# A change to a kernel

A Trainium2 kernel in raw Bass. Each change is traced through the code before it is run; then its result is given, and at the end why.

## The inputs

From the reference program:

~~~python
D_MODEL = 1024
BATCH = 1
SEQ = 256
DEPTH = 1
DEC_BATCH = 8
DEC_SEQ = 1
PAST_LEN = 2048
PAGE_SIZE = 128
POOL_WIDTH = 1024
POOL_WINDOWS = (2, 4, 8, 16)
POOL_GROUPS = len(POOL_WINDOWS)
POOL_GROUP_WIDTH = POOL_WIDTH // POOL_GROUPS
POOL_BUF = max(POOL_WINDOWS) - 1
RET_HEADS = 4
RET_QK_DIM = D_MODEL // RET_HEADS
RET_V_DIM = 2 * D_MODEL // RET_HEADS
RET_QK_WIDTH = RET_HEADS * RET_QK_DIM
RET_V_WIDTH = RET_HEADS * RET_V_DIM
RET_CHUNK = 128
ROPE_BASE = 10000.0
IN_SIZES = (POOL_WIDTH, RET_QK_WIDTH, RET_QK_WIDTH, RET_V_WIDTH, RET_V_WIDTH, D_MODEL, D_MODEL)
IN_WIDTH = sum(IN_SIZES)
IN_SPLITS = tuple(int(s) for s in np.cumsum(IN_SIZES)[:-1])
N_EXPERTS = 32
TOP_K = 4
D_EXPERT = D_MODEL
SWIGLU_LIMIT = 7.0
SWIGLU_ALPHA = 1.702
N_MOD = 6
EPS = 1e-6
kernel_name = "pool_retention_moe_adaln_decode_step"
_drawn_inputs = setup_inputs
def setup_inputs(seed: int = 0) -> dict:
    key = jax.random.key(seed)
    ks = jax.random.split(key, 24)
    f32 = jnp.float32
    D, E, F = D_MODEL, N_EXPERTS, D_EXPERT
    def nrm(k, shape, scale):
        return jax.random.normal(k, shape, f32) * scale
    return {
        "x_prompt": nrm(ks[0], (BATCH, SEQ, D), 1.0),
        "x_sample": nrm(ks[1], (DEC_BATCH, DEC_SEQ, D), 1.0),
        "c_prompt": nrm(ks[2], (BATCH, D), 1.0),
        "c_sample": nrm(ks[3], (DEC_BATCH, D), 1.0),
        "state_pool": nrm(ks[4], (DEPTH, DEC_BATCH, POOL_BUF, POOL_WIDTH), 1.0),
        "state_ret": nrm(ks[5], (DEPTH, DEC_BATCH, RET_HEADS, RET_QK_DIM, RET_V_DIM), 1.0),
        "w_ada": nrm(ks[6], (DEPTH, D, N_MOD * D), 0.5 * D ** -0.5),
        "b_ada": nrm(ks[7], (DEPTH, N_MOD * D), 0.02),
        "norm1_g": 1.0 + nrm(ks[8], (DEPTH, D), 0.1),
        "w_in": nrm(ks[9], (DEPTH, D, IN_WIDTH), D ** -0.5),
        "w_pool": nrm(ks[10], (DEPTH, POOL_GROUPS, POOL_GROUP_WIDTH, POOL_GROUP_WIDTH), POOL_GROUP_WIDTH ** -0.5),
        "pool_scale": 1.0 + nrm(ks[11], (DEPTH, POOL_WIDTH), 0.1),
        "w_up_pool": nrm(ks[12], (DEPTH, POOL_WIDTH, D), POOL_WIDTH ** -0.5),
        "w_up_ret": nrm(ks[13], (DEPTH, RET_V_WIDTH, D), RET_V_WIDTH ** -0.5),
        "w_out": nrm(ks[14], (DEPTH, D, D), D ** -0.5),
        "norm2_g": 1.0 + nrm(ks[15], (DEPTH, D), 0.1),
        "w_router": nrm(ks[16], (DEPTH, D, E), D ** -0.5),
        "b_router": nrm(ks[17], (DEPTH, E), 0.01),
        "w_expert_in": nrm(ks[18], (DEPTH, E, D, 2 * F), D ** -0.5),
        "b_expert_in": nrm(ks[19], (DEPTH, E, 2 * F), 0.01),
        "w_expert_out": nrm(ks[20], (DEPTH, E, F, D), F ** -0.5),
        "b_expert_out": nrm(ks[21], (DEPTH, E, D), 0.01),
        "final_norm_g": 1.0 + nrm(ks[22], (D,), 0.1),
    }
def setup_inputs(seed=0):
    import zlib
    import numpy as np
    out = dict(_drawn_inputs(seed))
    spreads = {}
    factors = {'pool_scale': 2.763, 'b_router': 7.716, 'b_expert_in': 29.991, 'b_expert_out': 36.611}
    for name, (base, spread) in spreads.items():
        noise = np.random.default_rng([zlib.crc32(name.encode()), seed]).standard_normal(out[name].shape)
        drawn = base * np.exp(spread * noise) if base else spread * noise
        out[name] = __import__('jax').numpy.asarray(drawn.astype(out[name].dtype))
    for name, factor in factors.items():
        out[name] = (out[name] * factor).astype(out[name].dtype)
    return out
~~~

## The kernel

This version passes the check below. Parts that the changes do not touch are left out, as marked.

~~~python
from contextlib import ExitStack
import numpy as np
import concourse.bass as bass
from concourse import mybir
F32 = mybir.dt.float32
F32R = mybir.dt.float32r
BF16 = mybir.dt.bfloat16
U32 = mybir.dt.uint32
I32 = mybir.dt.int32
ALU = mybir.AluOpType
ACT = mybir.ActivationFunctionType
AX = mybir.AxisListType.X
P = 128
D = 1024
KC = D // P
TP, TS = 256, 8
T = TP + TS
NB = 1 + TS
COL = 512
HEADS, QK, VD = 4, 256, 512
# ... lines 21 to 25 left out
E = 32
TOPK = 4
# ... lines 28 to 34 left out
IN_ORDER = (0, 1, 4, 5, 2, 3, 6, 7, 8, 9, 10, 11, 12, 13, 14, 15, 16, 17)
PLAIN = 10
STATES = 12
SPOTS = 4
V_TURNED = (4, 7, 5, 6)
RING = 3
# ... lines 41 to 44 left out
SLOTS = 32
SIDES = P // SLOTS
QUARTER = D // SIDES
OVERS = 8
ITEMS = E + T * TOPK // SLOTS
SLOT_STEPS = 2
CHUNKS = 6
GAMMA = [float(np.exp(np.log(np.float32(1) - np.float32(2) ** np.float32(-5 - h)))) for h in range(HEADS)]
TILES = [(0, P), (P, P), (TP, TS)]
# ... lines 54 to 82 left out
    put("iota", np.tile(np.arange(P), (P, 1)))
# ... lines 84 to 88 left out
    put("over", np.tile(SLOTS * np.arange(1, OVERS + 1), (P, 1)))
# ... lines 90 to 93 left out
def trunk_kernel(nc, x_prompt, x_sample, c_prompt, c_sample, state_pool, state_ret, w_ada, b_ada, norm1_g, w_in,
# ... lines 95 to 100 left out
    with ctx:
# ... lines 102 to 106 left out
        def new(name, shape, dt=F32):
            t = at(name, shape, top[0], dt)
            top[0] += size(shape, dt)
            return t
# ... lines 111 to 123 left out
        ring = [new(f"ring{s}", [P, KC, COL]) for s in range(RING)]
# ... lines 125 to 156 left out
        vslot = at("vslot", [P, KC, COL], v_at)
        o_rows = at("o_rows", [TS, HEADS * VD], v_at + 16384)
        o_rs = at("o_rs", [P, HEADS, T], v_at + 16384)
        mod_stage = [at("mod_stage0", [P, COL], work)] + [at(f"mod_stage{b}", [P, COL], s_stage_at + 2048 * (b - 1)) for b in (1, 2)]
        b_rows = [at(f"b_rows{b}", [P, COL], misc + 2048 * b) for b in range(2)]
        kdec = at("kdec", [P, 2, D], misc)
        o_sq = [at(f"o_sq{b}", [P, 4, T], misc + b * size([P, 4, T])) for b in range(2)]
# ... lines 164 to 170 stand in the diff
        bsplit_out = new("bsplit_out", [96, D], BF16)
        assert top[0] <= work + (G0 + 16) * T * 4
        top[0] = work + (G0 + 16) * T * 4
        xs = at("xs", [P, KC, T], top[0])
        xg = new("xg", [P, QUARTER])
# ... lines 176 to 178 left out
        act = new("act", [2 * SLOTS, COL])
# ... lines 180 to 186 left out
        sh_rows = new("sh_rows", [P, D])
        sh_sample = new("sh_sample", [TS, D])
# ... lines 189 to 191 left out
        rows = new("rows", [P, 3, D])
        assert top[0] <= v_at + 12544
        top[0] = v_at + 12544
        over_n = new("over_n", [E, OVERS])
        item_n = new("item_n", [E, 1])
        item_nb = new("item_nb", [E, P])
        cum_i = new("cum_i", [P, E], I32)
        item_due = new("item_due", [E, ITEMS + 1])
# ... lines 200 to 218 left out
        slots_u = new("slots_u", [P, ITEMS + 1], U32)
        slots_w = new("slots_w", [P, ITEMS + 1])
# ... lines 221 to 224 left out
        wk = new("wk", [P, 3, TOPK])
        wsum = new("wsum", [P, 3])
        rstd3 = new("rstd3", [P, 3])
# ... lines 228 to 233 stand in the diff
        b_part = at("b_part", [96, D], work + G0 * T * 4)
        b_half = at("b_half", [96, D], work + G0 * T * 4 + size([96, D]), BF16)
        y_out = [at(f"y_out{t}", [P, D], rows_at + 4096 * t) for t in range(3)]
        y_in = [at(f"y_in{t}", [P, D], ring_at + 4096 * t) for t in range(3)]
        y_sq = [at(f"y_sq{t}", [P, D], ring_at + 12288 + 4096 * t) for t in range(3)]
        ps = ctx.enter_context(nc.psum_tensor("ps", [P, 8, 512], F32))
        def const(name, rows=P):
            a, w = CONST[name]
            return ct[0:rows, a:a + w]
        ident = const("ident")
        ones = const("ones")
        def over(ap, n):
# ... lines 246 to 248 left out
        def sem(name):
            return ctx.enter_context(nc.semaphore(name))
# ... lines 251 to 256 left out
        loaded = [sem(f"loaded{s}") for s in range(RING)]
# ... lines 258 to 284 left out
        dve_step = sem("dve_step")
        x1_turned, x1_copied = sem("x1_turned"), sem("x1_copied")
        route_in, bias_in, mask_sum = sem("route_in"), sem("bias_in"), sem("mask_sum")
        routes_ready, exp_in, exp_out, ranked = sem("routes_ready"), sem("exp_in"), sem("exp_out"), sem("ranked")
        rows_biased, rows_kept, rows_back, shift_routed, sw_ready = sem("rows_biased"), sem("rows_kept"), sem("rows_back"), sem("shift_routed"), sem("sw_ready")
# ... lines 290 to 292 left out
        lt_ready, lt_turned, rstd3_ready = sem("lt_ready"), sem("lt_turned"), sem("rstd3_ready")
        rows_ready = sem("rows_ready")
        bias_split = sem("bias_split")
        counted, items_summed, dues_ready, dues_summed, xg_taken = sem("counted"), sem("items_summed"), sem("dues_ready"), sem("dues_summed"), sem("xg_taken")
        moe_loaded = [sem(f"moe_loaded{s}") for s in range(CHUNKS)]
        chunk_used = [sem(f"chunk_used{s}") for s in range(CHUNKS)]
        picked_ready, slots_ready, slots_taken = sem("picked_ready"), sem("slots_ready"), sem("slots_taken")
        bias_sel_ready, xg_ready, xg_turned, xgT_ready = sem("bias_sel_ready"), sem("xg_ready"), sem("xg_turned"), sem("xgT_ready")
# ... lines 301 to 309 stand in the diff
        for n in range(ADA_FIRST, ADA_CHUNKS):
            order += [("in", n - ADA_FIRST), ("ada", n)]
        shared = len(order)
        order += [("in", p) for p in range(ADA_CHUNKS - ADA_FIRST, IN_BLOCKS)]
        def slot_of(i):
            return i % RING if i < shared else 2 - i % 2
        def nth_of(i):
            return sum(slot_of(m) == slot_of(i) for m in range(i + 1))
        slot_loads = [sum(slot_of(m) == s for m in range(len(order))) for s in range(RING)]
# ... lines 319 to 331 left out
        def _(sp):
            def columns(w, c):
                return w.rearrange("(k p) n -> p k n", p=P)[:, :, c * COL:(c + 1) * COL]
            def fetch(i):
# ... lines 336 to 346 left out
                else:
                    sp.dma_start(ring[s][:], columns(w_in[0], IN_ORDER[n])).then_inc(loaded[s], 16)
# ... lines 349 to 371 left out
            for p in range(PLAIN + 4, IN_BLOCKS):
                first = (2, 6, 10, 14)[p - PLAIN - 4]
# ... lines 374 to 394 left out
            up(ring[2][:], loaded[2], w_out[0], 0)
            sp.wait_ge(up_ready, 3 * 7 + 1)
            up(ring[1][:], loaded[1], w_out[0], 1)
            def expert(e, j):
                if j < 4:
                    src = w_expert_in[0, e, 2 * P * j:2 * P * (j + 1)].rearrange("(p a) n -> p (a n)", a=2)
                else:
                    src = w_expert_out[0, e, COL * (j - 4):COL * (j - 3)].rearrange("(p a) n -> p (a n)", a=4)
# ... lines 403 to 414 stand in the diff
                due = sp.value_load(cum_i[0:1, e - 1:e], min_val=1, max_val=ITEMS)
                for j in range(CHUNKS):
# ... lines 417 to 427 stand in the diff
                sp.wait_ge(y_ready, t + 1)
                dst = y_prompt[0, t0:t0 + n] if t < 2 else y_sample[:, 0]
# ... lines 430 to 437 left out
        def _(pe):
# ... lines 439 to 454 left out
            def sum_squares(base):
                for k in range(KC):
                    pe.wait_ge(sq_ready, base + k + 1)
                    nc.tensor.matmul(ps[:, 6, 0:T], ones, sq[:, k % 2, :], start=(k == 0), stop=(k == KC - 1)).then_inc(sq_summed, 1)
# ... lines 459 to 504 left out
            def values_turned(first, end):
                for g in range(first, end):
# ... lines 507 to 518 left out
                    bank = V_TURNED[g % 4] if g < 9 else (5, 6, 4)[g - 9]
# ... lines 520 to 533 left out
            def retained(h, half):
# ... lines 535 to 538 left out
                for c in (2 * half, 2 * half + 1):
# ... lines 540 to 542 left out
                    cols = slice(h * VD + c * P, h * VD + (c + 1) * P)
# ... lines 544 to 714 left out
            pe.wait_ge(rows_back, 48)
            pe.wait_ge(rb_taken, 1)
            def scaled_turned(k):
# ... lines 718 to 721 left out
                nc.tensor.matmul(ps[E:2 * E, 6, 0:T], ones[:, 0:E], sq[:, k % 2, :], start=(k == 0), stop=(k == KC - 1)).then_inc(xs_used, 1)
# ... lines 723 to 728 left out
            for j in range(2):
                s = 2 - j
                pe.wait_ge(loaded[s], 16 * (slot_loads[s] + 2))
                for m in range(4):
# ... lines 733 to 735 left out
                    for k in range(KC):
                        mm = nc.tensor.matmul(ps[:, 4 + n % 2, 0:T], ring[s][:, k, m * P:(m + 1) * P], mergedT[:, k, :], start=(k == 0), stop=(k == KC - 1))
# ... lines 738 to 740 left out
            scaled_turned(KC - 1)
            pe.wait_ge(lt_ready, 1)
# ... lines 743 to 766 stand in the diff
                    t0, n = TILES[t]
                    if g >= 3:
                        pe.wait_ge(x1_copied, g - 2)
                    for k in range(4):
                        mm = turn(ps[0:n, (1, 6, 7)[g % 3], k * P:(k + 1) * P], xT[:, 4 * half + k, t0:t0 + n])
                    mm.then_inc(x1_turned, 1)
# ... lines 773 to 780 stand in the diff
                mm.then_inc(xg_ready, 1)
            def pick(q, e):
# ... lines 783 to 787 left out
            def turn_gathered(q):
                pe.wait_ge(xg_taken, q + 1)
# ... lines 790 to 794 left out
            def biases(q):
                pe.wait_ge(bias_sel_ready, q + 1)
                pe.wait_ge(hidden_taken, 2 * q + 2)
                for g in range(SIDES):
                    nc.tensor.matmul(side(0, g), bias_sel[:], bsplit[:, g * COL:(g + 1) * COL], start=True, stop=False)
            def hidden(j, e):
                pe.wait_ge(moe_loaded[j], e * 16 + 16)
                w = moe_ring[j][:].rearrange("p k n -> p (k n)").rearrange("p (a n) -> p a n", a=2)
                for a in range(2):
                    for g in range(SIDES):
                        mm = nc.tensor.matmul(side(0, g), xgT[:, a, j * SLOTS:(j + 1) * SLOTS], w[:, a, g * COL:(g + 1) * COL],
                                              start=False, stop=(j == 3 and a == 1))
# ... lines 807 to 813 stand in the diff
            def outward(q, e, final=False):
                pe.wait_ge(out_bias_ready, q + 1)
                pe.wait_ge(eo_taken, q + 1)
                for g in range(SIDES):
                    nc.tensor.matmul(side(2, g)[:, 0:QUARTER], bias_out[:], bsplit_out[:, g * QUARTER:(g + 1) * QUARTER], start=True, stop=False)
                pe.wait_ge(act_taken, q + 1)
                for h in range(2):
# ... lines 821 to 823 left out
                    w = moe_ring[4 + h][:].rearrange("p k n -> p (k n)").rearrange("p (a n) -> p a n", a=4)
                    for a in range(4):
                        for g in range(SIDES):
                            mm = nc.tensor.matmul(side(2, g)[:, 0:QUARTER], actT[:, a, h * SLOTS:(h + 1) * SLOTS], w[:, a, g * QUARTER:(g + 1) * QUARTER],
# ... lines 828 to 846 stand in the diff
                before = pe.value_load(item_i[0:1, bass.ds(q - 1, 1)], min_val=0, max_val=E - 1)
                e = pe.value_load(item_i[0:1, bass.ds(q, 1)], min_val=0, max_val=E - 1)
# ... lines 849 to 851 left out
                hidden(0, e)
                turn_hidden(q - 1)
                hidden(1, e)
# ... lines 855 to 861 left out
            last = pe.value_load(item_i[0:1, bass.ds(items - 1, 1)], min_val=0, max_val=E - 1)
# ... lines 863 to 872 left out
        def _(act_e):
# ... lines 874 to 893 left out
            def modulate(h, scale, shift0, count):
                act_e.wait_ge(normed, count)
                for k in range(KC):
                    nc.scalar.activation(h[:, k, 0:TP], h[:, k, 0:TP], ACT.Identity, bias=modT[:, shift0 + k, 0:1],
                                         scale=scale[:, k, 0:1]).then_inc(h_ready, 1)
# ... lines 899 to 906 left out
            def take_keys():
                act_e.wait_ge(late_const, 16)
                for g in range(4):
                    t, hp = g // 2, g % 2
                    act_e.wait_ge(k_turned, g + 1)
                    for h in (2 * hp, 2 * hp + 1):
                        nc.scalar.activation(kdec[:, t, h * QK:(h + 1) * QK], ps[:, V_TURNED[g], (h % 2) * QK:(h % 2 + 1) * QK], ACT.Copy,
                                             scale=const("kdecay")[:, t * HEADS + h:t * HEADS + h + 1]).then_inc(k_copied, 1)
            def take_values(first, end):
                for g in range(first, end):
                    c4, t = g // 3, g % 3
                    n = TILES[t][1]
                    bank = V_TURNED[g % 4] if g < 9 else (5, 6, 4)[g - 9]
                    act_e.wait_ge(v_turned, g + 1)
                    nc.scalar.copy(vtok[0:n, t, c4 * COL:(c4 + 1) * COL], ps[0:n, bank, :]).then_inc(v_copied, 1)
# ... lines 922 to 925 left out
            def make_outer(n):
# ... lines 927 to 930 left out
                for c in range(2):
                    nc.scalar.activation(outer[:, n % 2, c, :], ps[:, 4 + n % 2, :], ACT.Copy,
                                         scale=projT[:, K0 + 2 * h + c, TP + b:TP + b + 1]).then_inc(outer_ready, 1)
            def take_mixed(n):
# ... lines 935 to 937 left out
                nc.scalar.activation(projT[:, Q0 + n, :], ps[:, 6, 0:T], ACT.Copy, scale=vecT[:, 64 + n:65 + n]).then_inc(mix_taken, 1)
# ... lines 939 to 944 left out
            for p in range(IN_BLOCKS):
                first = 4 * IN_ORDER[p]
# ... lines 947 to 953 left out
                for j in range(4):
                    if p < PLAIN and j % 2 == 0:
                        act_e.wait_ge(in_ready, 4 * p + j + 1)
                        nc.scalar.copy(projT[:, first + j, :], ps[:, j, 0:T]).then_inc(even_taken, 1)
                    elif p >= PLAIN:
                        act_e.wait_ge(in_ready, 4 * p + j + 1)
                        nc.scalar.activation(projT[:, first + j, :], ps[:, j, 0:T], ACT.Silu if p < PLAIN + 4 else ACT.Sigmoid).then_inc(gate_taken, 1)
# ... lines 961 to 989 left out
            for k in range(KC):
                act_e.wait_ge(x1_ready, k + 1)
                if k >= 2:
                    act_e.wait_ge(xs_used, k - 1)
                nc.scalar.activation(xs[:, k, 0:TP], xT[:, k, 0:TP], ACT.Copy, scale=scale2[:, k, 0:1]).then_inc(xs_ready, 1)
# ... lines 995 to 1000 stand in the diff
            def take_gathered(q):
                act_e.wait_ge(xg_turned, q + 1)
                nc.scalar.copy(xgT[:].rearrange("p a s -> p (a s)"), ps[:, 3, 0:2 * P]).then_inc(xgT_ready, 1)
            def squash(q):
# ... lines 1005 to 1007 left out
                act_e.sem_inc(hidden_taken, 1)
                take_gathered(q + 1)
                act_e.wait_ge(glu_ready, q + 1)
                nc.scalar.activation(glu_s[:], glu_g[:], ACT.Sigmoid, scale=ALPHA).then_inc(sig_ready, 1)
# ... lines 1012 to 1023 left out
            def take_rows(first, end):
                for g in range(first, end):
# ... lines 1026 to 1028 left out
                    nc.scalar.copy(x1_rows[0:n, t, half * COL:(half + 1) * COL], ps[0:n, (1, 6, 7)[g % 3], :]).then_inc(x1_copied, 1)
# ... lines 1030 to 1049 left out
            nc.scalar.activation(rstd3[:], rstd3[:], ACT.Sqrt).then_inc(std_ready, 1)
# ... lines 1051 to 1057 left out
        def _(dve):
            done = [0]
            def step(ins):
                done[0] += 1
                ins.then_inc(dve_step, 1)
                dve.wait_ge(dve_step, done[0])
            tt, ts, stt, cp = nc.vector.tensor_tensor, nc.vector.tensor_scalar, nc.vector.scalar_tensor_tensor, nc.vector.tensor_copy
            step(nc.vector.memset(cT[:], 0.0))
            dve.wait_ge(c_turned, 1)
            cp(cT[:, :, 0:NB], ps[:, 7, 0:KC * NB].rearrange("p (k n) -> p k n", n=NB)).then_inc(c_copied, 1)
            dve.wait_ge(vec_turned, 1)
            cp(vecT[:], ps[:, 6, 0:72]).then_inc(vec_copied, 1)
            def norm(h, base):
                dve.wait_ge(sq_summed, base + KC)
                ts(rstd[:], ps[:, 6, 0:T], 1.0 / D, EPS, ALU.mult, ALU.add).then_inc(var_ready, 1)
# ... lines 1073 to 1075 left out
            def modulate_samples(h, scale, shift0):
                step(tt(h[:, :, TP:T], h[:, :, TP:T], scale[:, :, 1:NB], ALU.mult))
                tt(h[:, :, TP:T], h[:, :, TP:T], modT[:, shift0:shift0 + KC, 1:NB], ALU.add).then_inc(samples_ready, 1)
# ... lines 1079 to 1081 left out
            def stage_rows(b, ready):
                dve.wait_ge(ada_ready, ready)
                if b == 0:
                    cp(mod_stage[b][:], ps[:, 4 + b, :]).then_inc(ada_staged, 1)
                else:
                    dve.wait_ge(rows_biased, 16 * 8)
                    tt(mod_stage[b][:], ps[:, 4 + b, :], b_rows[b - 1][:], ALU.add).then_inc(ada_staged, 1)
            def take_columns(b):
# ... lines 1090 to 1092 left out
                if b == 0:
                    tt(mod, turned, vecT[:, 0:16].rearrange("p (g j) -> p g j", j=4).unsqueeze(3).broadcast_to([P, 4, 4, NB]), ALU.add).then_inc(mod_ready, 1)
                else:
                    cp(mod, turned).then_inc(mod_ready, 1)
# ... lines 1097 to 1099 left out
            stt(scale1[:], modT[:, 8:16, :], 1.0, each(vecT[:, 48:56], NB), ALU.add, ALU.mult).then_inc(normed, 1)
            dve.wait_ge(normed, 1)
            modulate_samples(hT, scale1, 0)
            def take_block(p, j):
                dve.wait_ge(in_ready, 4 * p + j + 1)
                cp(projT[:, 4 * IN_ORDER[p] + j, :], ps[:, j, 0:T]).then_inc(odd_taken, 1)
            def rotate(first, scale):
# ... lines 1107 to 1109 left out
                stt(rot_a[:], x2, scale, sin, ALU.mult, ALU.mult).then_inc(dve_step, 1)
                stt(rot_b[:], x1, scale, sin, ALU.mult, ALU.mult).then_inc(dve_step, 1)
                done[0] += 2
                dve.wait_ge(dve_step, done[0])
                stt(x1, x1, scale, cos, ALU.mult, ALU.mult).then_inc(dve_step, 1)
                stt(x2, x2, scale, cos, ALU.mult, ALU.mult).then_inc(dve_step, 1)
# ... lines 1116 to 1118 left out
                tt(x2, x2, rot_b[:], ALU.add).then_inc(dve_step, 1)
                done[0] += 2
                dve.wait_ge(dve_step, done[0])
                dve.sem_inc(rotated, 1)
# ... lines 1123 to 1136 left out
            tt(q_mask[:],
               projT[:, Q0:Q0 + KC, TP:T].unsqueeze(3).broadcast_to([P, KC, TS, TS]),
               const("eye8").rearrange("p (a b) -> p a b", b=TS).unsqueeze(1).broadcast_to([P, KC, TS, TS]), ALU.mult).then_inc(mask_ready, 1)
# ... lines 1140 to 1144 left out
            dve.sem_inc(pooled_s, 1)
# ... lines 1146 to 1155 left out
            for g in range(2):
                dve.wait_ge(tail_turned, g + 1)
                cp(u_rows[:, g * COL:(g + 1) * COL], ps[0:BUF + TS, 5 + g, :]).then_inc(tail_copied, 1)
            take_block(8, 3)
            take_block(9, 1)
            def take_scores(h):
# ... lines 1162 to 1165 left out
                tt(scoresT[:, h % 2, 0:TP], ps[:, 7, 0:TP], dec, ALU.mult).then_inc(score_taken, 1)
                tt(scoresT[:, h % 2, TP:TP + P], ps[:, 7, TP:TP + P], dec[:, 0:P], ALU.mult).then_inc(score_taken, 1)
            def take_state(n):
# ... lines 1169 to 1171 left out
                cp(s_stage[:, n % 2, :], ps[:, 4, :]).then_inc(state_taken, 1)
# ... lines 1173 to 1180 left out
            def split_low(i):
                rest, cols = vtok[0:TS, 2, i * D:(i + 1) * D], slice(i * D, (i + 1) * D)
# ... lines 1183 to 1185 left out
                dve.sem_inc(values_split, 1)
# ... lines 1187 to 1201 left out
            for n in range(TS * HEADS):
# ... lines 1203 to 1207 left out
                stt(at_h, at_h, GAMMA[h], outer[:, n % 2], ALU.mult, ALU.add).then_inc(s_updated, 1)
# ... lines 1209 to 1211 left out
            for h in range(HEADS):
                cp(o_rows[:, h * VD:(h + 1) * VD], ps[GROUP * h:GROUP * h + TS, 7, :]).then_inc(so_rows, 1)
            dve.wait_ge(so_turned, 1)
            cp(projT[:, V0:V0 + 16, TP:T], ps[:, 6, 0:16 * TS].rearrange("p (c t) -> p c t", t=TS)).then_inc(so_copied, 1)
            dve.wait_ge(o_summed, HEADS)
            ts(o_rs[:], ps[:, 4:8, 0:T], 1.0 / VD, EPS, ALU.mult, ALU.add).then_inc(var_ready, 1)
# ... lines 1218 to 1224 left out
            dve.sem_inc(o_normed, 1)
            dve.wait_ge(gate_taken, 4 * (IN_BLOCKS - PLAIN))
            for n in range(KC):
                dve.wait_ge(up_ready, 3 * (n + 1))
                b = 2 * (n % 2)
                step(tt(up_a[:], ps[:, b, 0:T], projT[:, GA0 + n, :], ALU.mult))
                step(tt(up_b[:], ps[:, b + 1, 0:T], projT[:, GB0 + n, :], ALU.mult))
                step(tt(mergedT[:, n, :], up_a[:], up_b[:], ALU.add))
                dve.sem_inc(up_taken, 1)
                if n == 1:
# ... lines 1235 to 1240 stand in the diff
                    step(cp(rb[:, 0:2, :], ps[:, 7, 0:2 * E].rearrange("p (t e) -> p t e", t=2)))
                    step(cp(rb[0:TS, 2, :], ps[0:TS, 7, 2 * E:3 * E]))
                    dve.sem_inc(rb_taken, 1)
            for n in range(KC):
# ... lines 1245 to 1247 left out
                step(tt(up_a[:, 0:TS], ps[:, 4 + n % 2, TP:T], modT[:, 16 + n, 1:NB], ALU.mult))
                step(stt(xT[:, n, 0:TP], ps[:, 4 + n % 2, 0:TP], modT[:, 16 + n, 0:1], xT[:, n, 0:TP], ALU.mult, ALU.add))
                tt(xT[:, n, TP:T], xT[:, n, TP:T], up_a[:, 0:TS], ALU.add).then_inc(x1_ready, 1)
                dve.wait_ge(x1_ready, n + 1)
                tt(xs[:, n, TP:T], xT[:, n, TP:T], scale2[:, n, 1:NB], ALU.mult).then_inc(xs_sample, 1)
            dve.wait_ge(xs_used, KC)
            cp(lt[:, 0:T], ps[0:2 * E, 6, 0:T]).then_inc(lt_ready, 1)
            dve.wait_ge(lt_turned, 1)
            turned = ps[:, 5, 0:6 * E].rearrange("p (t e) -> p t e", t=3)
            ts(rstd3[:], turned[:, :, E], 1.0 / D, EPS, ALU.mult, ALU.add).then_inc(var_ready, 1)
            dve.wait_ge(std_ready, 3)
            step(nc.vector.reciprocal(rstd3[:], rstd3[:]))
            dve.sem_inc(rstd3_ready, 1)
            step(tt(logits[:], turned[:, :, 0:E], each(rstd3[:], E), ALU.mult))
            step(tt(logits[:], logits[:], rb[:], ALU.add))
# ... lines 1263 to 1265 left out
            dve.sem_inc(exp_in, 1)
            for t in range(3):
                step(nc.vector.max_index(idx8[:, t, :], top8[:, t, :], logits[:, t, :]))
            step(cp(idxf[:], idx8[:]))
            shape = [P, 3, TOPK, E]
# ... lines 1271 to 1307 stand in the diff
            step(tt(slot_v[:, :, :, 0], maskt[:], each(const("slotval"), E), ALU.mult))
            dve.wait_ge(dues_summed, 1)
            order = const("iota")[:, 0:ITEMS + 1]
            step(ts(item_live[:], ps[:, 5, P:P + ITEMS + 1], float(E), None, ALU.is_lt))
            step(tt(item_e[:], ps[:, 5, P:P + ITEMS + 1], item_live[:], ALU.mult))
            step(cp(item_i[:], item_e[:]))
            step(tt(item_base[:], order, ps[:, 5, 2 * P:2 * P + ITEMS + 1], ALU.subtract))
            step(stt(item_base[:], item_base[:], float(SLOTS), item_live[:], ALU.mult, ALU.mult))
            dve.sem_inc(routes_ready, 1)
            items = dve.value_load(cum_i[0:1, E - 1:E], min_val=E, max_val=ITEMS)
            def choose(q, e):
                for t in range(3):
                    ts(picked[:, t, :], const("slot"), item_base[:, bass.ds(q, 1)], rankm[:, t, bass.ds(e, 1)], ALU.add, ALU.is_equal).then_inc(picked_ready, 1)
            def take_slots(q, at_q):
                dve.wait_ge(slots_ready, q + 1)
                ts(slots_u[:, at_q], ps[:, 5, 0:1], const("skip"), None, ALU.add).then_inc(slots_taken, 1)
                cp(slots_w[:, at_q], ps[:, 5, 1:2]).then_inc(slots_taken, 1)
            def take_gathered(q):
                dve.wait_ge(xg_ready, q + 1)
                cp(xg[:], ps[:, 6, 0:QUARTER]).then_inc(xg_taken, 1)
            take_slots(0, slice(0, 1))
            with dve.Fori(0, items) as q:
# ... lines 1330 to 1334 left out
                ts(glu_g[:], ps[0:2 * SLOTS, 0, :], LIMIT, None, ALU.min).then_inc(glu_ready, 1)
                dve.wait_ge(lin_ready, q + 1)
                ts(glu_l[:], lin[:], LIMIT, -LIMIT, ALU.min, ALU.max).then_inc(glu_step, 1)
                dve.wait_ge(glu_ready, q + 1)
                dve.sem_inc(hidden_taken, 1)
                dve.wait_ge(glu_step, 2 * q + 1)
                stt(glu_l[:], glu_l[:], 1.0, glu_g[:], ALU.add, ALU.mult).then_inc(glu_step, 1)
                dve.wait_ge(glu_step, 2 * q + 2)
# ... lines 1343 to 1349 stand in the diff
            def add_rows(t):
                n = TILES[t][1]
                bank = 0 if t < 2 else 6
                gates = ps[0:n, bank:bank + 2, :].rearrange("p b n -> p (b n)")
                dve.wait_ge(rows_in[t], 16)
                step(tt(y_out[t][0:n], y_in[t][0:n], gates, ALU.mult))
                tt(y_out[t][0:n], y_out[t][0:n], x1_rows[0:n, t, :], ALU.add).then_inc(y_added, 1)
            def variance(t):
                dve.wait_ge(y_squared, t + 1)
                ts(small[:, 5 + t:6 + t], small[:, 2 + t:3 + t], 1.0 / D, EPS, ALU.mult, ALU.add).then_inc(var_ready, 1)
            def finish_rows(t):
# ... lines 1361 to 1363 left out
                stt(y_out[t][0:n], y_out[t][0:n], small[0:n, 5 + t:6 + t], g_final[0:n], ALU.mult, ALU.mult).then_inc(y_ready, 1)
# ... lines 1365 to 1375 left out
        def _(pool):
            done = [0]
            def step(ins):
                done[0] += 1
                ins.then_inc(pool_step, 1)
                pool.wait_ge(pool_step, done[0])
            tt, ts, cp = nc.gpsimd.tensor_tensor, nc.gpsimd.tensor_scalar, nc.gpsimd.tensor_copy
            pool.wait_ge(h_ready, KC)
            pool.dma_start(ct[:, EARLY_W:CONST_W], consts[:, EARLY_W:CONST_W]).then_inc(late_const, 16)
            for g in range(8):
                pool.dma_start(b_rows[g // 4][GROUP * (g % 4):GROUP * (g % 4 + 1)],
                               b_ada[:, 2 * D + g * COL:2 * D + (g + 1) * COL].broadcast_to([GROUP, COL])).then_inc(rows_biased, 16)
# ... lines 1388 to 1403 left out
            pool.sem_inc(pool_done, 1)
# ... lines 1405 to 1409 left out
            for g in range(4):
                kind, half = g // 2, g % 2
                pool.dma_start(kept_rows[kind, :, half * COL:(half + 1) * COL], mod_stage[1 + kind][GROUP * (2 + half):GROUP * (2 + half) + NB]).then_inc(rows_kept, 16)
# ... lines 1413 to 1415 left out
            cp(sel_split[:], const("sel", 96)).then_inc(split_prepared, 1)
# ... lines 1417 to 1425 left out
            pool.dma_start(sh_rows[:], kept_rows[0, 0:1].broadcast_to([P, D])).then_inc(rows_back, 16)
            pool.dma_start(sh_sample[:], kept_rows[0, 1:NB]).then_inc(rows_back, 16)
            pool.wait_ge(o_normed, 1)
            pool.dma_start(gate_rows[:], kept_rows[1]).then_inc(rows_back, 16)
# ... lines 1430 to 1436 left out
            for full, dst in ((b_full[:, 0:D], bsplit[:, 0:D]), (b_full[:, D:2 * D], bsplit[:, D:2 * D]), (b_full_out[:], bsplit_out[:])):
                high = b_half[:]
                step(cp(high, full))
                step(cp(dst[0:32], high[0:32]))
                step(tt(b_part[:], full, high, ALU.subtract))
                step(cp(high, b_part[:]))
                step(cp(dst[32:64], high[32:64]))
                step(tt(full, b_part[:], high, ALU.subtract))
                step(cp(dst[64:96], full[64:96]))
            pool.sem_inc(bias_split, 1)
            step(nc.gpsimd.memset(b_full[:, 0:11 * P], 0.0))
            for i in range(2):
# ... lines 1449 to 1454 stand in the diff
            cp(bias_out[:], first).then_inc(out_bias_ready, 1)
            pool.wait_ge(routes_ready, 1)
            pool.dma_start(g_final[:], final_norm_g.unsqueeze(0).broadcast_to([P, D])).then_inc(late_in, 16)
            items = pool.value_load(cum_i[0:1, E - 1:E], min_val=E, max_val=ITEMS)
            def bias_column(dst, e, ready):
                column = const("eye96", 96)[:, bass.ds(e, 1)]
# ... lines 1461 to 1472 stand in the diff
                pool.wait_ge(eo_stored, q * 16 + 16)
# ... lines 1474 to 1486 stand in the diff
_INS = ["x_prompt", "x_sample", "c_prompt", "c_sample", "state_pool", "state_ret", "w_ada", "b_ada", "norm1_g", "w_in",
        "w_pool", "pool_scale", "w_up_pool", "w_up_ret", "w_out", "norm2_g", "w_router", "b_router", "w_expert_in",
# ... lines 1489 to 1506 left out
~~~

## The check

Each version is built for the chip and then run in the instruction-level simulator with its race detector on. The run must end, and the outputs must be finite and agree with the reference within bounds. A version can fail by a data race, a semaphore race, a deadlock, NaN or inf, wrong values, a read of memory that it has not written, or a refusal by the build. The simulator fills memory that was never written with NaN and refuses most reads of bytes that still belong to an earlier tile. The race detector takes semaphore waits and drains, with what follows from them, as order. Queue order serves between TensorE's matmuls and transposes, except in the row-tile case below; on another engine it does not order a compute instruction's write after an earlier compute instruction's read, whatever the distance. It also counts as data races, when nothing orders them, two engines on one PSUM bank and 32-partition quadrant, reads included; two matmuls from different row tiles of one tiling mode into one bank and quadrant; and two Pool instructions in which different Q7 cores both read or both write the same 16 partitions, the cores being counted from each operand's start partition. A wait on an engine's compute instruction covers its earlier compute instructions. Most reads of SBUF or PSUM bytes last written under another tensor's name are refused, padding included.

## Change 1, to the kernel above

~~~diff
--- before.py
+++ after.py
@@ -164,7 +164,8 @@
         outer = at("outer", [P, 2, 2, VD], misc)
         mergedT = projT[:, K0:K0 + KC, :]
         top[0] = work
-        moe_ring = list(ring) + [new(f"moe_ring{s}", [P, KC, COL]) for s in range(RING, CHUNKS)]
+        far = [new(f"moe_ring{s}", [P, KC, COL]) for s in range(RING, CHUNKS)]
+        moe_ring = [ring[0], far[0], far[2], ring[2], ring[1], far[1]]
         bsplit = new("bsplit", [96, 2 * D], BF16)
         routew = new("routew", [P, KC, E])
         rbias = new("rbias", [P, E])
@@ -228,6 +229,9 @@
         small = new("small", [P, 16])
         maskt = new("maskt", [P, 3, E])
         bias_out = new("bias_out", [96, SLOTS], BF16)
+        upper_h = new("upper_h", [P, P], BF16)
+        ones_h = new("ones_h", [P, P], BF16)
+        mask_h = new("mask_h", [P, 3, E], BF16)
         assert top[0] <= nc.sbuf_usable_end, (top[0], nc.sbuf_usable_end)
         b_full = at("b_full", [96, 2 * D], v_at + 16384)
         b_full_out = at("b_full_out", [96, D], work)
@@ -301,9 +305,9 @@
         hidden_taken, glu_ready, sig_ready, glu_step, act_ready = sem("hidden_taken"), sem("glu_ready"), sem("sig_ready"), sem("glu_step"), sem("act_ready")
         act_turned, act_taken = sem("act_turned"), sem("act_taken")
         eo_taken, eo_stored, rows_free, slot_u_ready = sem("eo_taken"), sem("eo_stored"), sem("rows_free"), sem("slot_u_ready")
-        pool_pace = sem("pool_pace")
+        paced = sem("paced")
         lin_ready = sem("lin_ready")
-        pe_pace, sp_pace = sem("pe_pace"), sem("sp_pace")
+        rows_scaled, last_rows_ready = sem("rows_scaled"), sem("last_rows_ready")
         rows_in, gates_spread = [sem(f"rows_in{t}") for t in range(3)], sem("gates_spread")
         y_added, y_squared, y_ready, y_stored = sem("y_added"), sem("y_squared"), sem("y_ready"), sem("y_stored")
         order = [("ada", n) for n in range(ADA_FIRST)]
@@ -403,12 +407,12 @@
                 sp.dma_start(moe_ring[j][:].rearrange("p k n -> p (k n)"), src).then_inc(moe_loaded[j], 16)
             sp.wait_ge(up_ready, 3 * KC)
             sp.wait_ge(bias_split, 1)
-            for j in (0, 3, 5):
+            for j in range(3):
                 expert(0, j)
             sp.wait_ge(out_ready, 4)
-            expert(0, 2)
+            expert(0, 3)
             sp.wait_ge(out_ready, KC)
-            for j in (1, 4):
+            for j in range(4, CHUNKS):
                 expert(0, j)
             sp.wait_ge(dues_ready, 1)
             for e in range(1, E):
@@ -417,11 +421,11 @@
                     sp.wait_ge(chunk_used[j], due)
                     expert(e, j)
             items = sp.value_load(cum_i[0:1, E - 1:E], min_val=E, max_val=ITEMS)
-            for j in range(2):
+            for j in (0, 4):
                 sp.wait_ge(chunk_used[j], items)
-                sp.sem_inc(sp_pace, 1)
+                sp.sem_inc(paced, 1)
             sp.wait_ge(rows_free, items + 1)
-            sp.sem_inc(sp_pace, 1)
+            sp.sem_inc(paced, 1)
             for t, (t0, n) in enumerate(TILES):
                 sp.dma_start(y_in[t][0:n], moe_rows[t0:t0 + n]).then_inc(rows_in[t], 16)
             for t, (t0, n) in enumerate(TILES):
@@ -743,24 +747,27 @@
             for t in range(3):
                 mm = turn(ps[:, 5, t * 2 * E:(t + 1) * 2 * E], lt[:, t * P:(t + 1) * P])
             mm.then_inc(lt_turned, 1)
+            COUNTS, ENDS, END = 3 * P, 3 * P + 1, 3 * P + 1 + E
             pe.wait_ge(mask_sum, 1)
             for t in range(3):
-                mm = nc.tensor.matmul(ps[0:E, 6, 3 * E:3 * E + 1], maskt[:, t, :], ones[:, 0:1], start=(t == 0), stop=(t == 2))
-            mm.then_inc(counted, 1)
-            for t in range(3):
                 for k in range(t + 1):
-                    mm = nc.tensor.matmul(ps[:, 5, t * E:(t + 1) * E], const("upper") if k == t else ones, maskt[:, k, :],
+                    mm = nc.tensor.matmul(ps[:, 5, t * E:(t + 1) * E], upper_h[:] if k == t else ones_h[:], mask_h[:, k, :],
                                           start=(k == 0), stop=(k == t))
             mm.then_inc(ranked, 1)
-            pe.wait_ge(items_summed, 1)
-            for last, table in ((False, "upper"), (True, "ident")):
-                nc.tensor.matmul(ps[:, 6, 0:E], item_nb[:], const(table, E)[:, 0:E], start=not last, stop=last)
-            for last, table in ((False, "upper"), (True, "ident")):
-                mm = nc.tensor.matmul(ps[0:E, 6, E:E + 1], const(table, E)[:, 0:E], item_nb[:, 0:1], start=not last, stop=last)
+            for t in range(3):
+                mm = nc.tensor.matmul(ps[0:E, 5, COUNTS:COUNTS + 1], mask_h[:, t, :], ones_h[:, 0:1], start=(t == 0), stop=(t == 2))
             mm.then_inc(counted, 1)
-            pe.wait_ge(dues_ready, 1)
-            nc.tensor.matmul(ps[:, 5, P:P + ITEMS + 1], ones[0:E], item_due[:], start=True, stop=True)
-            nc.tensor.matmul(ps[:, 5, 2 * P:2 * P + ITEMS + 1], item_nb[:], item_due[:], start=True, stop=True).then_inc(dues_summed, 1)
+            def ends_counted():
+                pe.wait_ge(items_summed, 1)
+                for last, table in ((False, "upper"), (True, "ident")):
+                    nc.tensor.matmul(ps[:, 5, ENDS:ENDS + E], item_nb[:], const(table, E)[:, 0:E], start=not last, stop=last)
+                for last, table in ((False, "upper"), (True, "ident")):
+                    mm = nc.tensor.matmul(ps[0:E, 5, END:END + 1], const(table, E)[:, 0:E], item_nb[:, 0:1], start=not last, stop=last)
+                mm.then_inc(counted, 1)
+            def items_due():
+                pe.wait_ge(dues_ready, 1)
+                nc.tensor.matmul(ps[:, 5, P:P + ITEMS + 1], ones[0:E], item_due[:], start=True, stop=True)
+                nc.tensor.matmul(ps[:, 5, 2 * P:2 * P + ITEMS + 1], item_nb[:], item_due[:], start=True, stop=True).then_inc(dues_summed, 1)
             def rows_turned_back(first, end):
                 for g in range(first, end):
                     t, half = g // 2, g % 2
@@ -773,8 +780,10 @@
             def gather(q, first=False):
                 pe.wait_ge(picked_ready, 3 * q + 3)
                 for t, (t0, n) in enumerate(TILES):
-                    if first:
-                        pe.wait_ge(rows_ready, 2 * t + 2)
+                    if first and t < 2:
+                        pe.wait_ge(rows_ready, t + 1)
+                    elif first:
+                        pe.wait_ge(last_rows_ready, 2)
                     for g in range(SIDES):
                         mm = nc.tensor.matmul(side(6, g)[:, 0:QUARTER], picked[0:n, t, 0:SLOTS], rows[0:n, t, g * QUARTER:(g + 1) * QUARTER],
                                               start=(t == 0), stop=(t == 2))
@@ -807,7 +816,7 @@
                 mm.then_inc(chunk_used[j], 1)
             def turn_hidden(q):
                 pe.wait_ge(act_ready, q + 1)
-                pe.sem_inc(pe_pace, 1)
+                pe.sem_inc(paced, 1)
                 for a in range(4):
                     mm = turn(ps[:, 4, 2 * SLOTS * a:2 * SLOTS * (a + 1)], act[:].rearrange("s (p a) -> s a p", a=4)[:, a, :])
                 mm.then_inc(act_turned, 1)
@@ -828,19 +837,21 @@
                                                   start=False, stop=(h == 1 and a == 3))
                     mm.then_inc(chunk_used[4 + h], 1)
             gather(0, True)
+            ends_counted()
             biases(0)
             turn_gathered(0)
             pe.wait_ge(xgT_ready, 1)
             hidden(0, 0)
+            items_due()
+            hidden(1, 0)
             pe.wait_ge(routes_ready, 1)
             pick(0, None)
-            hidden(1, 0)
+            hidden(2, 0)
             items = pe.value_load(cum_i[0:1, E - 1:E], min_val=E, max_val=ITEMS)
             second = pe.value_load(item_i[0:1, 1:2], min_val=0, max_val=E - 1)
             pe.wait_ge(slots_taken, SLOT_STEPS)
             pick(1, second)
             gather(1)
-            hidden(2, 0)
             hidden(3, 0)
             turn_gathered(1)
             with pe.Fori(1, items) as q:
@@ -995,6 +1006,10 @@
                 nc.scalar.activation(sq[:, k % 2, :], xT[:, k, :], ACT.Square).then_inc(sq_ready, 1)
             act_e.wait_ge(var_ready, 3)
             nc.scalar.activation(rstd3[:], rstd3[:], ACT.Sqrt).then_inc(std_ready, 1)
+            act_e.wait_ge(rstd3_ready, 1)
+            for t in range(2):
+                for h in range(2):
+                    nc.scalar.activation(rows[:, t, h * COL:(h + 1) * COL], ps[:, 2 * t + h, :], ACT.Copy, scale=rstd3[:, t:t + 1]).then_inc(rows_scaled, 1)
             act_e.wait_ge(exp_in, 1)
             nc.scalar.activation(wk[:], wk[:], ACT.Exp).then_inc(exp_out, 1)
             act_e.sem_inc(eo_taken, 1)
@@ -1235,6 +1250,8 @@
                     dve.wait_ge(shift_routed, 1)
                     tt(sw[:], ps[0:NB, 4, 0:E], rbias[0:NB], ALU.add).then_inc(sw_ready, 1)
                 elif n == 2:
+                    step(cp(upper_h[:], const("upper")))
+                    step(cp(ones_h[:], ones))
                     step(nc.vector.memset(rb[:], 0.0))
                     step(nc.vector.memset(lt[:], 0.0))
                     dve.wait_ge(spread_rows, 1)
@@ -1271,37 +1288,31 @@
             step(tt(onehot[:], const("iota3").rearrange("p (t e) -> p t e", t=3).unsqueeze(2).broadcast_to(shape),
                     idxf[:, :, 0:TOPK].unsqueeze(3).broadcast_to(shape), ALU.is_equal))
             step(nc.vector.tensor_reduce(maskt[:], onehot[:].rearrange("p t k e -> p t e k"), AX, ALU.add))
+            step(cp(mask_h[:], maskt[:]))
             dve.sem_inc(mask_sum, 1)
-            def scale_rows(t):
-                n = TILES[t][1]
-                for h in range(2):
-                    bank = 2 * t + h if t < 2 else (7, 4)[h]
-                    cols = slice(h * COL, (h + 1) * COL)
-                    shift = sh_rows[:, cols] if t < 2 else sh_sample[:, cols]
-                    stt(rows[0:n, t, cols], ps[0:n, bank, :], rstd3[0:n, t:t + 1], shift, ALU.mult, ALU.add).then_inc(rows_ready, 1)
-            scale_rows(0)
-            dve.wait_ge(counted, 1)
-            step(ts(over_n[:], const("over", E), ps[0:E, 6, 3 * E:3 * E + 1], None, ALU.is_lt))
-            step(nc.vector.tensor_reduce(item_n[:], over_n[:], AX, ALU.add))
-            step(ts(item_nb[:], ones[0:E], item_n[:, 0:1], 1.0, ALU.mult, ALU.add))
-            dve.sem_inc(items_summed, 1)
-            scale_rows(1)
+            for h in range(2):
+                cols = slice(h * COL, (h + 1) * COL)
+                stt(rows[0:TS, 2, cols], ps[0:TS, (7, 4)[h], :], rstd3[0:TS, 2:3], sh_sample[:, cols], ALU.mult, ALU.add).then_inc(last_rows_ready, 1)
             dve.wait_ge(ranked, 1)
             step(stt(rankm[:], ps[:, 5, 0:3 * E].rearrange("p (t e) -> p t e", t=3), SKIP, maskt[:], ALU.add, ALU.mult))
             step(ts(rankm[:], rankm[:], -SKIP, None, ALU.add))
             dve.sem_inc(hidden_taken, 2)
             for t in range(3):
                 ts(picked[:, t, :], const("slot"), rankm[:, t, 0:1], None, ALU.is_equal).then_inc(picked_ready, 1)
+            dve.wait_ge(counted, 1)
+            step(ts(over_n[:], const("over", E), ps[0:E, 5, 3 * P:3 * P + 1], None, ALU.is_lt))
+            step(nc.vector.tensor_reduce(item_n[:], over_n[:], AX, ALU.add))
+            step(ts(item_nb[:], ones[0:E], item_n[:, 0:1], 1.0, ALU.mult, ALU.add))
+            dve.sem_inc(items_summed, 1)
+            dve.wait_ge(xg_ready, 1)
+            cp(xg[:], ps[:, 6, 0:QUARTER]).then_inc(xg_taken, 1)
             dve.wait_ge(counted, 2)
-            step(ts(item_due[:], const("iota", E)[:, 0:ITEMS + 1], ps[0:E, 6, E:E + 1], None, ALU.is_ge))
-            step(cp(cum_i[:], ps[:, 6, 0:E]))
+            step(ts(item_due[:], const("iota", E)[:, 0:ITEMS + 1], ps[0:E, 5, 3 * P + 1 + E:3 * P + 2 + E], None, ALU.is_ge))
+            step(cp(cum_i[:], ps[:, 5, 3 * P + 1:3 * P + 1 + E]))
             dve.sem_inc(dues_ready, 1)
-            scale_rows(2)
             dve.wait_ge(exp_out, 1)
             step(nc.vector.tensor_reduce(wsum[:], wk[:], AX, ALU.add))
             step(nc.vector.reciprocal(wsum[:], wsum[:]))
-            dve.wait_ge(xg_ready, 1)
-            cp(xg[:], ps[:, 6, 0:QUARTER]).then_inc(xg_taken, 1)
             step(tt(wk[:], wk[:], each(wsum[:], TOPK), ALU.mult))
             step(tt(product[:], onehot[:], wk[:].unsqueeze(3).broadcast_to(shape), ALU.mult))
             step(nc.vector.tensor_reduce(slot_v[:, :, :, 1], product[:].rearrange("p t k e -> p t e k"), AX, ALU.add))
@@ -1343,7 +1354,7 @@
                 dve.wait_ge(sig_ready, q + 1)
                 tt(act[:], glu_l[:], glu_s[:], ALU.mult).then_inc(act_ready, 1)
                 take_slots(q + 1, bass.ds(q + 1, 1))
-            for j in range(2, CHUNKS):
+            for j in range(1, CHUNKS):
                 dve.wait_ge(chunk_used[j], items)
             step(nc.vector.memset(small[:, 2:5], 0.0))
             dve.wait_ge(gates_spread, 1)
@@ -1449,6 +1460,10 @@
                 pool.dma_start(moe_rows.rearrange("t n -> (t n)").rearrange("(p i n) -> p i n", p=96, i=2)[:, i, :], b_full[:, 0:11 * P]).then_inc(moe_cleared, 16)
             pool.wait_ge(moe_cleared, 32)
             pool.sem_inc(rows_free, 1)
+            pool.wait_ge(rows_back, 48)
+            for t in range(2):
+                pool.wait_ge(rows_scaled, 2 * t + 2)
+                tt(rows[:, t, :], rows[:, t, :], sh_rows[:], ALU.add).then_inc(rows_ready, 1)
             pool.wait_ge(mask_sum, 1)
             first = const("eye96", 96)[:, 0:1].broadcast_to([96, SLOTS])
             cp(bias_sel[:], first).then_inc(bias_sel_ready, 1)
@@ -1461,12 +1476,12 @@
                 cp(dst[:], column.broadcast_to([96, SLOTS])).then_inc(ready, 1)
             def scatter(q, here):
                 pool.wait_ge(eo_taken, q + 2)
-                pool.sem_inc(pool_pace, 1)
+                pool.sem_inc(paced, 1)
                 cp(slot_u[:], slots_u[:, bass.ds(q, 1)]).then_inc(slot_u_ready, 1)
                 if here is not None:
                     bias_column(bias_out, here, out_bias_ready)
                 pool.wait_ge(slot_u_ready, q + 1)
-                pool.sem_inc(pool_pace, 1)
+                pool.sem_inc(paced, 1)
                 pool.indirect_dma_start(out=moe_rows, out_offset=bass.IndirectOffsetOnAxis(ap=slot_u[0:SLOTS, 0:1], axis=0),
                                         in_=ostage[:], in_offset=None,
                                         bounds_check=T - 1, oob_is_err=False, compute_op=ALU.add).then_inc(eo_stored, 16)
@@ -1474,13 +1489,13 @@
                 pool.sem_inc(rows_free, 1)
             second = pool.value_load(item_i[0:1, 1:2], min_val=0, max_val=E - 1)
             pool.wait_ge(chunk_used[0], 1)
-            pool.sem_inc(pool_pace, 1)
+            pool.sem_inc(paced, 1)
             bias_column(bias_sel, second, bias_sel_ready)
             with pool.Fori(1, items) as q:
                 here = pool.value_load(item_i[0:1, bass.ds(q, 1)], min_val=0, max_val=E - 1)
                 after = pool.value_load(item_i[0:1, bass.ds(q + 1, 1)], min_val=0, max_val=E - 1)
                 pool.wait_ge(chunk_used[0], q + 1)
-                pool.sem_inc(pool_pace, 1)
+                pool.sem_inc(paced, 1)
                 bias_column(bias_sel, after, bias_sel_ready)
                 scatter(q - 1, here)
             scatter(items - 1, None)
~~~

### Trace

1. Hunks in order.
- `moe_ring` becomes [ring0, far0, far2, ring2, ring1, far1].
- New bf16 tiles are `upper_h`, `ones_h` and `mask_h`.
- The pace semaphores merge into `paced`. `rows_scaled` and `last_rows_ready` are new.
- SP changes the first expert loads to j=0..2, then 3, then 4..5. Its final waits move to chunks (0, 4).
- PE computes ranks first in bf16 (bank 5, columns 0:96), then counts in bank 5, column 384. Ends go to bank 5, columns 385:417 and column 417. `ends_counted` and `items_due` are called later.
- `gather(0, True)` waits on `rows_ready` 1 and 2 and on `last_rows_ready` 2. `hidden(1, 0)` and `hidden(2, 0)` move earlier.
- ACT scales `rows` for t=0,1 out of banks 0..3. Pool adds `sh_rows`.
- DVE builds the bf16 tables, reads ranks before counts, and takes `xg` earlier. Its final chunk waits become 1..5.

2. Do the remapped chunks load into buffers still in use? By physical buffer:
- ring0 (before j=0, now j=0) loads after `up_ready` 24 and `bias_split`.
- far0 (before j=3, now j=1) and far2 (before j=5, now j=2) load at that same point.
- ring2 (before j=2, now j=3) loads after `out_ready` 4.
- ring1 (before j=1, now j=4) and far1 (before j=4, now j=5) load after `out_ready` 8.

Each buffer keeps its gate. The first w_out block is read from ring 2 (`s = 2 - j`, j=0) and ends at output 4. The second is read from ring 1 and ends at output 8. `b_full_out` lies at `work`, under far0, and Pool's last use of it precedes `pool.sem_inc(bias_split, 1)`, with each op stepped.

3. Final reuse. A chunk buffer is 8*512*4 = 16384 bytes. `y_in` covers ring bytes 0..12288, inside ring0, which is chunk 0. SP waits `chunk_used[0]` for `items` before those DMAs. `y_sq` covers 12288..24576, which is ring0 and ring1, chunks 0 and 4. DVE waits chunks 1..5, and `rows_in` carries SP's wait on chunk 0. No chunk is left without a waiter.

4. `paced` receives increments from SP, PE and Pool. No printed line waits on it, so no printed wait can be met by the wrong increment.

5. Bank 5 layout: ITEMS = 32 + 264*4/32 = 65. Ranks take 0:96, due sums 128:194 and 256:322, counts 384, ends 385:417, and END 417. All are below 512 and disjoint. A `start=True` clears only the written bits, not data, per the Trainium skill's PSUM page, and each accumulation group is finished before the next starts. Finished rank values therefore survive the counts group.

6. Now that ranks and counts share bank 5, is DVE's rank read ordered against the count matmuls? PE issues:
- `pe.wait_ge(mask_sum, 1)`
- six rank matmuls into `ps[:, 5, t * E:(t + 1) * E]`, the last with `mm.then_inc(ranked, 1)`
- three matmuls into `ps[0:E, 5, COUNTS:COUNTS + 1]`, the last with `mm.then_inc(counted, 1)`.

DVE issues:
- `dve.sem_inc(mask_sum, 1)`
- two `stt` writes of `rows[0:TS, 2, cols]` from banks 7 and 4
- `dve.wait_ge(ranked, 1)`
- `step(stt(rankm[:], ps[:, 5, 0:3 * E]...` over all 128 partitions.

`ranked` = 1 covers only the rank matmuls and those before them. The count matmuls come after that increment. They write partitions 0:32 of bank 5, which is quadrant 0, and DVE's read includes quadrant 0 of bank 5.

7. Does any other edge order the pair? In one direction, DVE would need `counted` >= 1 before the read. `dve.wait_ge(counted, 1)` stands after the rankm steps, the `hidden_taken` increment and the three `picked` writes. In the other direction, PE would need a wait on something DVE does after the read. Between `ranked` and the counts PE has no wait at all; its next wait on DVE progress is `picked_ready` 3 in `gather`, after the counts. The two `last_rows_ready` ops feed a wait in `gather`, also later. ACT's and Pool's signals (`rows_scaled`, `rows_ready`) are not consulted by DVE before the read. The pair is unordered in both directions. The columns differ (0:96 against 384), but the conflict goes by bank and quadrant, and the Trainium skill's PSUM page says that disjoint columns still collide.

8. The old code did not have this pair. Counts stood in bank 6, columns 96:97, and ended before the ranks. DVE's bank 6 read followed `counted` 1 while PE wrote only bank 5.

9. Remaining bank 5 accesses.
- DVE's count read follows `counted` 1. PE's next bank 5 write is in `ends_counted`, after `items_summed`, which DVE posts after that read.
- The ends reads follow `counted` 2. `items_due` waits `dues_ready`, posted after both reads.
- `pick(0)` follows `routes_ready`.

These are ordered.

10. ACT's reads of banks 0..3 follow `rstd3_ready`. DVE posts it after `lt_turned`, which PE posts after `scaled_turned(KC - 1)`, so the turned data is complete. PE rewrites banks 0 and 3 only after `gather(0, True)` waited `rows_ready` 2, which Pool posts after `rows_scaled` 4. Pool's add reads and writes SBUF only, legal for GpSimd. `sh_rows` is covered by `pool.wait_ge(rows_back, 48)`.

11. Deadlock? DVE waits `xg_ready` 1, and PE's gather needs `picked_ready` 3 (posted earlier), `rows_ready` 2 and `last_rows_ready` 2, all reachable. Then `ends_counted` needs `items_summed`, posted before DVE's `xg_ready` wait. `items_due` comes after `hidden(0, 0)`, which needs `xgT_ready` and `bias_sel_ready`; Pool posts the latter after `mask_sum`. No cycle appears.

12. Precision and space. Mask values are 0 or 1 and the tables appear to hold 0/1, exact in bf16 with fp32 accumulation. `upper_h`, `ones_h` and `mask_h` add 256+256+192 = 704 bytes per partition. The full space sum cannot be formed from the printed lines.

13. Weighing: step 6 is a missing order that no schedule supplies, since the detector goes by semaphore order. The other hunks close. The forecast is a data race report on PSUM bank 5, quadrant 0, between the PE count matmuls and DVE's `rankm` read, met before the expert loop.

Verdict before the run: it fails with a data race (chance of passing: 4 in 100).

### Result

The version failed with a data race.

~~~text
PsumBankConflict: PSUM bank conflict (core 0): DVE READ(ps) and the earlier PE WRITE(ps) both use PSUM bank 5, partitions 0-31, and nothing orders them: the earlier instruction is PE instruction #1332 and engine DVE is only synchronized with PE instructions through #1329.
Prior Instruction I-2651 :  PE Matmult out=[dt.float32@ps_set+2944:[[4096, 32], [1, 1]]] in=[dt.bfloat16@ones_h_154_set:[[128, 128], [1, 1]], dt.bfloat16@mask_h_155_set+64:[[96, 128], [1, 32]]] start_tensor_calc=False stop_tensor_calc=True tile_size=(128, 32) tile_position=(0, 0)  update:S[counted]++1
Current Instruction I-4142 : DVE TensorScalarPtr wait:S[ranked]>=1 out=[dt.float32@rankm_139_set:[[96, 128], [1, 96]]] in=[dt.float32@ps_set+2560:[[4096, 128], [1, 96]], 4096, dt.float32@maskt_151_set:[[96, 128], [1, 96]]] op0=AluOpType.add reverse0=False op1=AluOpType.mult reverse1=False apply_transpose=False is_tensor_scalar_addr=False is_scalar_tensor_tensor=True is_tensor_tensor_scan=False negate_second_output=False  update:S[dve_step]++1
~~~

## Trying a fix

Step 6 found it: the waiting `rankm` read (I-4142, `ranked` >= 1) reaches PE #1329 only, while the last count matmul is #1332, I-2651. The read must follow `counted` 1; gathering overwrites bank 6, so moving that existing wait beats moving the counts.

~~~diff
--- before.py
+++ after.py
@@ -1295,4 +1295,5 @@
                 stt(rows[0:TS, 2, cols], ps[0:TS, (7, 4)[h], :], rstd3[0:TS, 2:3], sh_sample[:, cols], ALU.mult, ALU.add).then_inc(last_rows_ready, 1)
             dve.wait_ge(ranked, 1)
+            dve.wait_ge(counted, 1)
             step(stt(rankm[:], ps[:, 5, 0:3 * E].rearrange("p (t e) -> p t e", t=3), SKIP, maskt[:], ALU.add, ALU.mult))
             step(ts(rankm[:], rankm[:], -SKIP, None, ALU.add))
@@ -1300,5 +1301,4 @@
             for t in range(3):
                 ts(picked[:, t, :], const("slot"), rankm[:, t, 0:1], None, ALU.is_equal).then_inc(picked_ready, 1)
-            dve.wait_ge(counted, 1)
             step(ts(over_n[:], const("over", E), ps[0:E, 5, 3 * P:3 * P + 1], None, ALU.is_lt))
             step(nc.vector.tensor_reduce(item_n[:], over_n[:], AX, ALU.add))
~~~

All three count matmuls now end before either `rankm` or `over_n` reads bank 5, and the next PE write there waits on `items_summed`. PE posts `counted` without a wait after `ranked`, so no cycle arises, and the second increment stays ordered behind the moved wait. No space is added. The remaining risk is a later fault that the first report hid, such as ACT's earlier writes of `rows` or the new chunk order. Chance of passing: 84 in 100.

The patched version passed the check.

The run confirms that waiting for `counted` before the `rankm` read closes the conflict, and the hunks pass together; no run tested one alone, and the patched version was not run on a chip. The patch cures the fault. It gives up one overlap: `rankm`, and with it `picked` and the first gather, now waits for the three count matmuls. The read did not have to follow `counted`: a wait on PE for the `rankm` read, placed before the counts, would order the pair as well.

## Why change 1 failed

The rule, from the check's statement and the Trainium skill's PSUM page, goes by bank and 32-partition quadrant, whatever the columns. Before the change the counts stood in bank 6, and PE issued them before the ranks, so the wait for `ranked` covered them too. The change undid both: it put the counts in bank 5 and behind the increment of `ranked`.

A chip is exposed too: that page records overlapping PE writes and DVE reads raising `PSUM_COLLISION` and spoiling the read. Whether these short accesses overlap in time on a chip was not tested.

The trace in hindsight. Steps 6 and 7 decided it, and both hold. The layout in step 5 recounts correctly, and so does the SBUF growth in step 12. The patched version keeps the remapped chunks, the ACT and Pool row scaling and the earlier hidden calls, and its pass bears out what steps 2, 3, 10 and 11 say of them. Step 12 guessed the contents of the tables ("appear to hold 0/1"), and step 4 reached only printed waits.

To carry over. When a change moves or reorders accesses to a PSUM bank that two engines use, check by bank and 32-partition quadrant, not by column, that each pair across engines is ordered one way or the other. A wait on one matmul's increment does not cover the matmuls issued after it: where those write the bank and quadrant being read, either the reader waits for those too, or they wait for the read.
